# A change to a kernel

A Trainium2 kernel in raw Bass. Each change is traced through the code before it is run; then its result is given, and at the end why.

## The inputs

From the reference program:

~~~python
D_MODEL = 1024
BATCH = 1
SEQ = 512
DEPTH = 1
DEC_BATCH = 8
DEC_SEQ = 8
PAST_LEN = 4096
PAGE_SIZE = 128
N_META = 16
D_LRU = 1024
LRU_BLOCKS = 16
LRU_BW = D_LRU // LRU_BLOCKS
LRU_CONV = 4
LRU_C = 8.0
ML_HEADS = 4
D_ML = 1024
ML_DH = D_ML // ML_HEADS
MLSTM_CHUNK = 64
D_FF = 2816
FFN_CONV = 3
N_IN = D_LRU + 4 * D_ML + 2 * ML_HEADS + 2 * D_MODEL
EPS = 1e-6
kernel_name = "hawk_mlstm_parallel_gated_convffn_step"
~~~

The reference program's inputs, by name, type and shape:

~~~text
x_prompt: float32 [1, 512, 1024]
x_sample: float32 [8, 8, 1024]
state_lru_conv: float32 [1, 8, 3, 1024]
state_lru_h: float32 [1, 8, 1024]
state_mlstm_C: float32 [1, 8, 4, 256, 256]
state_mlstm_n: float32 [1, 8, 4, 256]
state_mlstm_m: float32 [1, 8, 4]
state_ffn_conv: float32 [1, 8, 2, 5632]
meta_tokens: float32 [16, 1024]
norm1_g: float32 [1, 1024]
w_in: float32 [1, 1024, 7176]
b_in: float32 [1, 7176]
lru_conv_w: float32 [1, 4, 1024]
lru_conv_b: float32 [1, 1024]
lru_w_r: float32 [1, 16, 64, 64]
lru_b_r: float32 [1, 1024]
lru_w_i: float32 [1, 16, 64, 64]
lru_b_i: float32 [1, 1024]
lru_lambda: float32 [1, 1024]
mlstm_head_g: float32 [1, 1024]
w_branch_a: float32 [1, 1024, 1024]
w_branch_b: float32 [1, 1024, 1024]
w_out: float32 [1, 1024, 1024]
norm2_g: float32 [1, 1024]
w_up: float32 [1, 1024, 5632]
ffn_conv_w: float32 [1, 3, 5632]
ffn_conv_b: float32 [1, 5632]
w_down: float32 [1, 2816, 1024]
final_g: float32 [1024]
~~~

## The kernel

This version passes the check below. Parts that the changes do not touch are left out, as marked.

~~~python
import numpy as np
import concourse.bass as bass
from concourse import mybir
from contextlib import ExitStack
F32 = mybir.dt.float32
F32R = mybir.dt.float32r
ALU = mybir.AluOpType
ACT = mybir.ActivationFunctionType
AX = mybir.AxisListType
ds = bass.ds
D = 1024
P = 128
# ... lines 13 to 29 left out
UPT = 2 * FF // P
# ... lines 31 to 91 left out
def proj_slot(h, n):
    return TILES["proj", h, n] % 2 if h else (T_HEAD0 + n) % 2
def main_tile(g):
    if g < 16:
        return T_U + g
    return TILES["proj", 0, g - 16] if g < 24 else T_WA + g - 24
TW = TT * P
PAIR = 2 * LS
VW = DH + 1
VE = DH + 2
SPILL = (2, 6, 7)
def his(h, what, c=0):
    if c == 0:
        return 11 * h + ("values", "probs").index(what) + 1
    return 11 * h + 3 * c + ("state", "probs", "queries").index(what)
def lows(h, what, c=0):
    if c == 0:
        return 15 * h + ("values", "probs", "keys").index(what) + 1
    return 15 * h + 4 * c + ("state", "probs", "keys", "queries").index(what)
ORDER = (0, 2, 4, 6, 1, 3, 5, 7)
NKW, NZ = TT + 2, TT + NB
C_SLOTS = NB
def z_of_keys(kappa):
    h, j = divmod(kappa, NKW)
    return NZ * h + (j + 1 if j < TT else TT + 4 * (j - TT + 1))
T_WB = T_NEXT
T_OUT = T_WB + 8
T_FFN = T_OUT + 8
FC_SET = P // 18
FC = -(-UPT // FC_SET)
TB = 4 * T
SLOT = 4 * HK * P
WS = P + 16
LINE = 256
SHIFT = 192
UP0 = FW - 1
US0 = UP0 + SEQ
UG = FW - 1 + LS
UW_F = US0 + UG * NS
CV_N = SEQ + UG * NB
NPAIR = UPT // 2
QK = KT // 2
QN = QK * P
QT = (TD + 2) // 2 + 1
QS = T - QT - M0
UH_F = SEQ + UP0 - QS
GROUP, LAG, GROUPS = 4, 5, 6
RING = 7
def group_size(g):
    return min(GROUP, NPAIR - GROUP * g)
def down_at(i):
    g, step = divmod(i - LAG, GROUP)
    return (g, 2 * step) if 0 <= g < GROUPS - 2 and i < NPAIR else None
def weight_order():
# ... lines 146 to 161 stand in the diff
    yield "T4", NPAIR - 1
    yield "D", g0, 1
    yield "D", g0, 2
    for m in range(3):
        yield "D", g1, m
    for m in range(3, 8):
        yield "D", g0, m
        yield "D", g1, m
PIECES = tuple(weight_order())
UNIT = {key: n for n, key in enumerate(PIECES)}
DOWN = tuple(key for key in PIECES if key[0] == "D")
DOWN_AT = {key: n for n, key in enumerate(DOWN)}
QUARTER = {"B11": 0, "B21": 1, "T1": 2, "B22": 3, "T3": 4}
X_FIRST = {"B11": 1, "T3": 2}
X_LATER = {"B21": 1, "T1": 2, "T2": 3, "T4": 4, "B22": 5}
def x_count(op, k):
    return 2 * k + X_FIRST[op] if op in X_FIRST else 2 * QK + 5 * k + X_LATER[op]
FINAL = 8 * (GROUPS - 2)
PE_ONCE = {name: n + 1 for n, name in enumerate(("rms_turned", "gate_psum", "gate_summed", "lc_done", "gt_done", "n_turned", "ssum_done", "fc_done"))}
ACT_ONCE = {name: n + 1 for n, name in enumerate(("rms_copied", "lam_exp", "gate_copied", "gate_evicted", "gate_exp", "lc_ready", "guard_ready", "n_ready", "frms", "fc_evicted"))}
def pair_in(i):
# ... lines 183 to 189 stand in the diff
    return SPLIT_AT[key]
def unit_done(*key):
    return T_FFN + UNIT[key] + 1
def down_out_count(n):
    return T_FFN + n
# ... lines 195 to 207 stand in the diff
    yield "T2", 0
    yield "T4", 0
    for i in range(NPAIR + 1):
        if 0 < i < NPAIR:
            yield "T4", i
        if i + 1 < NPAIR:
            yield "T3", i + 1
        if i + 1 < NPAIR:
            yield "T1", i + 1
        if i + 1 < NPAIR:
            yield "T2", i + 1
def copy_order():
    for i in range(NPAIR + 1):
        if i < NPAIR:
            yield "P1", i
        if i < NPAIR:
            yield "P5", i
        if i < NPAIR:
            yield "P2", i
def tap_order():
    for i in range(NPAIR + 1):
        if i:
            yield "gate", i - 1
        if i:
            yield "value", i - 1
def numbered(keys):
    return {key: n + 1 for n, key in enumerate(keys)}
ADDED = numbered(key for key in sum_order() if key[0] != "C21")
SCALED = numbered(sum_order())
READY = numbered(key for key in sum_order() if key[0] in ("C21", "C22"))
WEIGHT_SUM = numbered(weight_sum_order())
COPIED = numbered(copy_order())
TAPPED = numbered(tap_order())
class Chain:
    def __init__(self, eng, sem):
        self.eng, self.sem, self.base, self.n = eng, sem, 0, 0
    def __call__(self, ins):
        ins.then_inc(self.sem, 1)
        self.n += 1
        return ins
    def wait(self):
        self.eng.wait_ge(self.sem, self.base + self.n)
    def link(self, ins):
        self(ins)
        self.wait()
    def loop(self, first, last, per, body):
        start = self.n
        with self.eng.Fori(first, last) as i:
            self.base = start + per * (i - first)
            self.n = 0
            body(i)
            assert self.n == per, (self.n, per)
        self.base, self.n = 0, start + per * (last - first)
def grouped(ap, g):
# ... lines 262 to 269 left out
def hybrid_layer(nc, a, o):
    w_in, b_in = a["w_in"][0], a["b_in"][0]
    ctx = ExitStack()
    with ctx:
# ... lines 274 to 390 left out
        s_one, s_two, s_five = sb("sum_one", [P, QT], r), sb("sum_two", [P, QT], r + 1184), sb("part_five", [P, QT], r + 2 * 1184)
# ... lines 392 to 394 left out
        later_sum = {op: sb(f"weight_sum_{op}", [P, QN], r + 4 * QN * n) for n, op in enumerate(("T2", "T4"))}
# ... lines 396 to 398 left out
        x_ops = ("B11", "T3", "B21", "T1", "T2", "T4", "B22")
# ... lines 400 to 416 left out
        def piece(key):
            if key[0] == "D":
                return dst[DOWN_AT[key] % 2][:, 0:P * group_size(key[1])]
            if key[0] in ("T2", "T4"):
                return later_sum[key[0]][:, :] if key[1] else fst[0][:, ("T2", "T4").index(key[0])]
# ... lines 422 to 501 left out
        def acc(i, op):
            return {"B21": acc_b, "T1": acc_c, "B22": acc_c}[op] if op in ("B21", "T1", "B22") else acc_a[i % 2]
# ... lines 504 to 513 left out
        piece_split_dve = sem("piece_split_dve")
        pair_loaded = [sem("pair_loaded0"), sem("pair_loaded1")]
        w_hi, w_lo, piece_rounded, piece_split = sem("w_hi"), sem("w_lo"), sem("piece_rounded"), sem("piece_split")
# ... lines 517 to 554 left out
        d_loaded, t_done, part_copied = [sem("d_loaded0"), sem("d_loaded1")], sem("t_done"), sem("part_copied")
        sum_added, sum_scaled, val_conv, hist_done = sem("sum_added"), sem("sum_scaled"), sem("val_conv"), sem("hist_done")
        up_ready, tap_done = sem("up_ready"), sem("tap_done")
# ... lines 558 to 575 left out
        def _(sp):
# ... lines 577 to 775 left out
                        for j in range(2):
                            store_blocks(j, kdram, k_stored, 4 * (h + 1))
                c_load(h, 6)
                c_load(h, 7)
                next_load(h, 0)
                if h + 1 < HEADS:
                    load_tokens(h + 1, kt[(h + 1) % 2][:, :, :], kdram, k_stored, kt_in[(h + 1) % 2])
                    sp.wait_ge(vt_in[h % 2], moved(h))
                    for j in range(2):
                        store_blocks(j, vdram, v_stored, 4 * (h + 1) + 2)
                sp.wait_ge(z_evicted, NZ * h + TT)
                sp.dma_start(o["p_mlstm_C"][0, 0, h].rearrange("(i p) v -> p i v", p=P), cp[h % 2][:, :, 0:DH]
                             ).then_inc(cp_out, 16)
                if h + 1 == HEADS:
                    sp.wait_ge(x_spill, 48)
                    sp.dma_start(merged[:, SPILL[0]:SPILL[2], M0:], mdram).then_inc(x_spill, 16)
                for idx in range(4):
                    c_store(h, idx)
                next_load(h, 1)
                if h + 1 < HEADS:
                    load_tokens(h + 1, vt[(h + 1) % 2][:, :, 0:DH], vdram, v_stored, vt_in[(h + 1) % 2])
                if h + 1 < HEADS:
                    for idx in range(4):
                        c_load(h + 1, idx)
                for idx in range(4, 8):
                    c_store(h, idx)
                if h + 2 < HEADS:
                    c_load(h + 1, 4)
                    c_load(h + 1, 5)
                    spread_load(h + 2)
            for j in (2, 3):
                sp.wait_ge(w_lo, B_WB + j - 1)
                load(B_WB + j, (B_WB + j) % 2, wb, slice(P * j, P * j + P))
            sp.wait_ge(head_done, 2 * HEADS)
            sp.wait_ge(cp_out, 16 * HEADS)
            for n in range(C_SLOTS):
                sp.wait_ge(c_out[n], 16 * HEADS)
            sp.wait_ge(hb_lo, 8)
            sp.wait_ge(x_spill, 16)
            sp.wait_ge(rms_out, 16)
            sp.dma_start(flat(resid[:, :, :]), xdram).then_inc(x2_in, 16)
            for i in range(2, 4):
                for j in range(2):
                    b = B_WB + 2 * i + j
                    sp.wait_ge(w_lo, b - 1)
                    load(b, (B_WB + j) % 2, wb, slice(256 * i + 128 * j, 256 * i + 128 * j + P))
                if i == 2:
                    sp.dma_start(rrow[:, :], rdram.rearrange("(o t) -> o t", o=1)[:, 0:T].to_broadcast([P, T])
                                 ).then_inc(x2_in, 16)
            sp.wait_ge(act_once, ACT_ONCE["n_ready"])
            sp.dma_start(o["p_mlstm_n"].rearrange("l b h (i p) -> (l b h i) p", p=P), n_rows[0:8, :]).then_inc(n_out, 16)
            sp.dma_start(o["s_mlstm_n"].rearrange("l b h (i p) -> (l b h i) p", p=P), n_rows[8:72, :]).then_inc(n_out, 16)
            w_up, w_down = a["w_up"][0], a["w_down"][0]
            def load_pair(i):
# ... lines 830 to 838 stand in the diff
            def load_down(g, m):
                n = DOWN_AT["D", g, m]
                if n >= 2:
                    sp.wait_ge(piece_split, split_done(*DOWN[n - 2]))
                sp.dma_start(dst[n % 2][:, 0:P * group_size(g)].rearrange("p (k m) -> p k m", m=P),
                             w_down.rearrange("(k p) m -> p k m", p=P)[:, GROUP * g:GROUP * g + group_size(g), P * m:P * m + P]
                             ).then_inc(d_loaded[n % 2], 16)
            for f in range(8):
                if f == 4:
                    sp.wait_ge(m_done, 8)
                    load_pair(0)
                b = B_OUT + f
                sp.wait_ge(w_lo, b - 1)
                load(b, b % 2, a["w_out"][0], slice(P * f, P * f + P))
            sp.wait_ge(sq_added, 8)
            sp.wait_ge(x2_lo, x_count("B22", QK - 1))
            load_pair(1)
            for i in range(1, NPAIR):
                d = down_at(i + 1)
                if d:
                    load_down(*d)
                if i + 1 < NPAIR:
                    load_pair(i + 1)
                if d:
                    load_down(d[0], d[1] + 1)
            sp.wait_ge(n_out, 32)
            for key in DOWN[FINAL:]:
                load_down(key[1], key[2])
            def fc_store(j):
                def blocks(rows_):
                    c = rows_.rearrange("r (ft c) -> r ft c", c=P)
                    return c[:, j:UPT:FC_SET]
                n, r0 = len(range(j, UPT, FC_SET)), 18 * j
                sp.dma_start(blocks(o["p_ffn_conv"][0, 0]), fout[r0:r0 + 2, 0:n]).then_inc(f_out, 16)
                sp.dma_start(blocks(o["s_ffn_conv"][0].rearrange("b j c -> (b j) c")), fout[r0 + 2:r0 + 18, 0:n]
                             ).then_inc(f_out, 16)
            def store_feature(m):
                sp.wait_ge(y_turned, m + 1)
                for a_ in range(4):
                    d0 = P * m + 32 * a_
                    sp.dma_start(ydram.rearrange("(b t) d -> t b d", t=32)[:, :, d0:d0 + 32],
                                 y_blocks[m % 3][32 * a_:32 * a_ + 32, :].rearrange("p (b f) -> p b f", f=32)
                                 ).then_inc(y_stored[m % 3], 16)
            for m in range(4):
                store_feature(m)
            sp.wait_ge(act_once, ACT_ONCE["fc_evicted"])
            for m in range(4, 6):
                store_feature(m)
            for n in range(3):
                sp.wait_ge(y_stored[n], 16 * 4 * 2)
            sp.dma_start(y[:, 0:TT - 1, 0:6 * P], ydram[0:SEQ, 0:6 * P].rearrange("(i p) d -> p i d", p=P)
                         ).then_inc(y_in, 16)
            sp.dma_start(y[0:TD - SEQ, TT - 1, 0:6 * P], ydram[SEQ:TD, 0:6 * P]).then_inc(y_in, 16)
            for j in range(FC_SET):
# ... lines 893 to 905 left out
        def _(pool):
# ... lines 907 to 971 left out
            for n, key in enumerate(PIECES):
                if key[0] in SPLIT_BY_DVE:
                    continue
                pool.wait_ge(piece_rounded, rounded(*key))
                pool.tensor_tensor(in_blocks(flo[n % RING], key), packed(piece(key)),
                                   in_blocks(fhi[n % RING], key).bitcast(F32), ALU.subtract).then_inc(piece_split, 1)
        @block.scalar
        def _(act):
# ... lines 980 to 1295 left out
            def ahead(*key):
                if UNIT[key] + RING < len(PIECES):
                    piece_hi(UNIT[key] + RING)
# ... lines 1299 to 1303 left out
            for f in range(8):
# ... lines 1305 to 1309 left out
                if f < QK:
                    x_high("B11", k_, one, f)
                    act.activation(xsum[:, k_], two, ACT.Copy, scale=gain(f))
                    act.wait_ge(x2_sum, f + 1)
                    x_high("T3", k_, xdiff[:, :], f)
                else:
                    n = QK + 3 * k_
                    x_high("B21", k_, one, f)
                    act.wait_ge(x2_sum, n + 1)
                    x_high("T1", k_, xsum[:, k_])
                    act.wait_ge(x2_sum, n + 2)
                    x_high("T2", k_, xdiff[:, :])
                    x_high("T4", k_, two, f)
                    act.wait_ge(x2_sum, n + 3)
                    x_high("B22", k_, xfour[:, :])
                if f:
                    act.wait_ge(sq_added, f)
                act.activation(xsq[:, :], resid[:, f, M0:], ACT.Square).then_inc(xsq_done, 1)
                if f == 4:
                    piece_hi(0)
                    piece_hi(1)
                elif f == 6:
                    piece_hi(2)
                    piece_hi(3)
            act.wait_ge(tile_done, T_OUT + 8)
            act.wait_ge(w_lo, B_FFN)
            for n in range(4, RING):
                if n == 5:
                    act.wait_ge(pe_once, PE_ONCE["ssum_done"])
                    act.activation(rbc[:, :], of(wide[1], M0), ACT.Sqrt, scale=1.0 / D, bias=eps).then_inc(act_once, 1)
                piece_hi(n)
            hist = cols[:, C_FC:C_FC + P * NB].rearrange("p (b c) -> p b c", c=P)
            def history(i, j):
                ft = i + UPT // 2 * j
                if i:
                    act.wait_ge(gate_conv if j else val_conv, i)
                act.activation(grouped(up[:, j, US0:UW_F - UG], UG)[:, :, 0:FW - 1], hist[:, :, ft:ft + UPT + 1:UPT], ACT.Copy
                               ).then_inc(hist_done, 1)
            def part_one(i):
                act.wait_ge(tile_done, unit_done("B11", i))
                if i:
                    act.wait_ge(sum_added, ADDED["C11", i - 1])
                act.activation(s_one[:, 0:QS], acc(i, "B11")[:, 0:QS], ACT.Copy).then_inc(part_copied, 1)
            def part_five(i):
                act.wait_ge(tile_done, unit_done("T1", i))
                if i:
                    act.wait_ge(sum_added, ADDED["C22", i - 1])
                act.activation(s_five[:, :], acc(i, "T1"), ACT.Copy).then_inc(part_copied, 1)
            def part_two(i):
                act.wait_ge(tile_done, unit_done("T2", i))
                if i:
                    act.wait_ge(sum_added, ADDED["C12", i - 1])
                act.activation(s_two[:, 0:QS], acc(i, "T2")[:, 0:QS], ACT.Copy).then_inc(part_copied, 1)
            def first_tap(i, j):
                ft = i + UPT // 2 * j
                act.wait_ge(up_ready, READY["C22" if j else "C21", i])
                act.wait_ge(hist_done, 2 * i + 2)
                if i:
                    act.wait_ge(g_lo if j else prod_done, i)
                act.activation(cv[j], up[:, j, 0:CV_N], ACT.Identity,
                               scale=cols[:, C_FCW[0] + ft:C_FCW[0] + ft + 1], bias=cols[:, C_FCB + ft:C_FCB + ft + 1]
                               ).then_inc(tap_done, 1)
            def gelu(i):
                act.wait_ge(gate_conv, i + 1)
                act.activation(cv[1], cv[1], ACT.Gelu_apprx_tanh).then_inc(gelu_done, 1)
            def product_hi(i):
                g, k_ = divmod(i, GROUP)
                act.wait_ge(prod_done, i + 1)
                if g >= 2:
                    act.wait_ge(tile_done, unit_done("D", g - 2, 7))
                act.activation(gh[g % 2][:, k_, 0:SEQ], cv[1][:, 0:SEQ], ACT.Copy).then_inc(g_hi, 1)
                act.activation(gh[g % 2][:, k_, SEQ:], sample_product, ACT.Copy).then_inc(g_hi, 1)
            history(0, 0)
            history(0, 1)
            for i in range(NPAIR):
                d = down_at(i)
                part_one(i)
# ... lines 1387 to 1410 stand in the diff
                    history(i, 1)
            def square(m):
                act.wait_ge(tile_evicted, down_out_count(FINAL + m + 1))
                if m >= 3:
                    act.wait_ge(fin_acc, m - 2)
                act.activation((facc if m == 0 else fsq[1 + m % 2])[:, META:T], resid[:, m, META:], ACT.Square
                               ).then_inc(fin_sq, 1)
                act.wait_ge(fin_sq, m + 1)
                act.activation(resid[:, m, META:], resid[:, m, META:], ACT.Copy,
                               scale=cols[:, C_FG + m:C_FG + m + 1]).then_inc(fin_gain, 1)
            i, g0, g1 = NPAIR - 1, GROUPS - 2, GROUPS - 1
            first_tap(i, 1)
            ahead("D", g0, 0)
            gelu(i)
            ahead("T4", i)
            first_tap(i, 0)
            ahead("D", g0, 1)
            ahead("D", g0, 2)
            product_hi(i)
            ahead("D", g1, 0)
            ahead("D", g1, 1)
            square(0)
            ahead("D", g1, 2)
            square(1)
            ahead("D", g0, 3)
            square(2)
            ahead("D", g1, 3)
            ahead("D", g0, 4)
            square(3)
            full = UPT // FC_SET
            rest = 18 * (UPT - FC_SET * full)
            act.wait_ge(pe_once, PE_ONCE["fc_done"])
            st(act.activation(flat(fout[:, 0:full]), bank2(0)[0:18 * FC_SET, 0:P * full], ACT.Copy))
            st.wait()
            act.activation(fout[0:rest, full], bank2(0)[0:rest, P * full:P * full + P], ACT.Copy
                           ).then_inc(act_once, 1)
            for m in range(4, 7):
                square(m)
            act.activation(misc[:, 205:206], eps, ACT.Sqrt)
            act.wait_ge(fin_acc, 5)
            for n, (t0, t1) in enumerate(((META, CUT), (CUT, T))):
                act.wait_ge(fin_first, n + 1)
                act.activation(fsq[2][:, t0:t1], resid[:, 7, t0:t1], ACT.Square).then_inc(fin_sq, 1)
            def root(n):
                i0, i1 = (0, 2) if n == 0 else (2, TT)
                act.wait_ge(fin_sum, n + 1)
                act.activation(rmsf[:, i0:i1], fsum[n], ACT.Sqrt, scale=1.0 / D, bias=eps).then_inc(fin_root, 1)
            root(0)
            for i in range(TT):
                n = P if i < TT - 1 else TD - SEQ
                if i == 2:
                    root(1)
                act.wait_ge(fin_rms, 1 if i < 2 else 2)
# ... lines 1464 to 1466 left out
        def _(dve):
# ... lines 1468 to 1936 left out
            def weight_sum_two(i):
                w = fst[i % 2]
                dve.wait_ge(t_done, WEIGHT_SUM["T1", i])
                if i == 0:
                    dve.wait_ge(piece_split, split_done("B11", 0))
                elif i == 1:
                    dve.wait_ge(tile_done, T_OUT + 8)
                else:
                    dve.wait_ge(piece_split, split_done("T2", i - 1))
                tt(piece(("T2", i)), w[:, 2], w[:, 3], ALU.subtract).then_inc(t_done, 1)
            def weight_sum_four(i):
                dve.wait_ge(t_done, WEIGHT_SUM["T2", i])
                if i == 0:
                    dve.wait_ge(piece_split, split_done("B21", 0))
                elif i > 1:
                    dve.wait_ge(piece_split, split_done("T4", i - 1))
                tt(piece(("T4", i)), fst[i % 2][:, 1], piece(("T2", i)), ALU.add).then_inc(t_done, 1)
# ... lines 1954 to 1964 left out
            for f in range(8):
# ... lines 1966 to 1971 left out
                if f < QK:
                    tt(xdiff[:, :], one, two, ALU.subtract).then_inc(x2_sum, 1)
                    x_low("B11", k_, one, f)
                    x_low("T3", k_, xdiff[:, :], f)
                else:
                    n = QK + 3 * k_
                    dve.wait_ge(x2_hi, x_count("T3", k_))
# ... lines 1979 to 1983 left out
                    x_low("B21", k_, one, f)
                    x_low("T1", k_, xsum[:, k_])
                    x_low("T2", k_, xdiff[:, :])
                    x_low("T4", k_, two, f)
                    dve.wait_ge(x2_sum, n + 3)
                    x_low("B22", k_, xfour[:, :])
# ... lines 1990 to 2011 left out
            def weight_low(*key):
                n = UNIT[key]
                dve.wait_ge(piece_rounded, rounded(*key))
                tt(in_blocks(flo[n % RING], key), packed(piece(key)), in_blocks(fhi[n % RING], key).bitcast(F32), ALU.subtract
                   ).then_inc(piece_split_dve, 1)
# ... lines 2017 to 2022 left out
            def sum_one_one(i):
                b = acc(i, "B21")[:, 0:QS]
                dve.wait_ge(part_copied, COPIED["P1", i])
                dve.wait_ge(tile_done, unit_done("B21", i))
                tt(b, s_one[:, 0:QS], b, ALU.add).then_inc(sum_added, 1)
                dve.wait_ge(sum_added, ADDED["C11", i])
                if i:
                    dve.wait_ge(val_conv, i)
                tt(up[:, 0, 0:QS], b, rbc[:, 0:QS], ALU.mult).then_inc(sum_scaled, 1)
            def sum_one_two(i):
                c = acc(i, "B22")[:, 0:QS]
                dve.wait_ge(part_copied, COPIED["P2", i])
                dve.wait_ge(tile_done, unit_done("B22", i))
                tt(c, s_two[:, 0:QS], c, ALU.add).then_inc(sum_added, 1)
                dve.wait_ge(sum_added, ADDED["C12", i])
                if i:
                    dve.wait_ge(gate_conv, i)
                tt(up[:, 1, 0:QS], c, rbc[:, 0:QS], ALU.mult).then_inc(sum_scaled, 1)
            def second_half(i, j, z):
                st(tt(up[:, j, QS:US0], z[:, 0:UH_F], rtwo[:, 0:UH_F], ALU.mult))
                ins = tt(sample_rows(up[:, j])[:, :, FW - 1:], grouped(z[:, UH_F:QT], LS), grouped(rtwo[:, UH_F:QT], LS),
                         ALU.mult)
                ins.then_inc(sum_scaled, 1)
                dve.wait_ge(sum_scaled, SCALED["C22" if j else "C21", i])
                last_rows(i, j)
            def sum_two_two(i):
                b = acc(i, "B21")
                dve.wait_ge(part_copied, COPIED["P5", i])
                dve.wait_ge(tile_done, unit_done("T3", i))
                dve.wait_ge(sum_scaled, SCALED["C11", i])
                tt(b, s_five[:, :], acc(i, "T3"), ALU.add).then_inc(sum_added, 1)
                dve.wait_ge(sum_added, ADDED["C22", i])
                second_half(i, 1, b)
            def two_one(i):
                dve.wait_ge(tile_done, unit_done("T4", i))
                second_half(i, 0, acc(i, "T4"))
            def other_taps(i, j):
                ft, U, c_ = i + UPT // 2 * j, up[:, j], cv[j]
                w = [cols[:, C_FCW[m] + ft:C_FCW[m] + ft + 1] for m in range(FW)]
                dve.wait_ge(tap_done, TAPPED["gate" if j else "value", i])
                st.link(mul_add(c_, U[:, 1:1 + CV_N], w[1], c_))
                mul_add(c_, U[:, 2:2 + CV_N], w[2], c_).then_inc(gate_conv if j else val_conv, 1)
            def sample_conv(c_):
                return bass.AP(c_.tensor, c_.offset + US0, [c_.ap[0], [UG, NB], [1, LS]])
            def product(i):
                dve.wait_ge(gelu_done, i + 1)
                dve.wait_ge(val_conv, i + 1)
                st(tt(grouped(sample_product, LS), sample_conv(val_taps[:, :]), sample_conv(cv[1]), ALU.mult))
                st.wait()
                tt(cv[1][:, 0:SEQ], cv[0][:, 0:SEQ], cv[1][:, 0:SEQ], ALU.mult).then_inc(prod_done, 1)
            def product_lo(i):
                g, k_ = divmod(i, GROUP)
                dve.wait_ge(g_hi, 2 * i + 1)
                st(tt(gl[g % 2][:, k_, 0:SEQ], cv[1][:, 0:SEQ], gh[g % 2][:, k_, 0:SEQ].bitcast(F32), ALU.subtract))
                st.wait()
                dve.wait_ge(g_hi, 2 * i + 2)
                tt(gl[g % 2][:, k_, SEQ:], sample_product, gh[g % 2][:, k_, SEQ:].bitcast(F32), ALU.subtract).then_inc(g_lo, 1)
            def down_evict(g, m):
                dve.wait_ge(tile_done, unit_done("D", g, m))
                tt(resid[:, m, META:], of_down(down_out(g, m), META), resid[:, m, META:], ALU.add).then_inc(tile_evicted, 1)
            st.wait()
# ... lines 2084 to 2114 stand in the diff
            product(i - 1)
            product_lo(i - 1)
            for m in range(7):
                down_evict(GROUPS - 1, m)
                if m == 0:
                    for b_ in (facc, fsq[2], f7):
                        st(dve.memset(b_[:, 0:META], 0.0))
                        st(dve.memset(b_[:, T:FIN], 0.0))
                    st.wait()
                if m >= 2:
                    accumulate(m - 1)
                if m < 6:
                    dve.wait_ge(fin_gain, m + 1)
                    if m > 2:
                        dve.wait_ge(y_stored[m % 3], 16 * 4)
                    dve.transpose(y_blocks[m % 3][:, :], resid[:, m, META:]).then_inc(y_turned, 1)
            z = down_out(GROUPS - 1, 7)
            accumulate(6)
            dve.wait_ge(tile_done, unit_done("D", GROUPS - 1, 7))
            for t0, t1 in ((META, CUT), (CUT, T)):
                tt(resid[:, 7, t0:t1], of_down(z, t0, t1), resid[:, 7, t0:t1], ALU.add).then_inc(fin_first, 1)
            for n, (t0, t1) in enumerate(((META, CUT), (CUT, T))):
                dve.wait_ge(fin_first, n + 1)
                ts(f7[:, t0:t1], resid[:, 7, t0:t1], cols[:, C_FG + 7:C_FG + 8], None, ALU.mult).then_inc(fin_last, 1)
            dve.wait_ge(fin_sq, 9)
            dve.wait_ge(fin_acc, 6)
            tt(facc[:, CUT:T], facc[:, CUT:T], fsq[2][:, CUT:T], ALU.add).then_inc(fin_acc, 1)
            def inverse(n):
                i0, i1 = (0, 2) if n == 0 else (2, TT)
                dve.wait_ge(fin_root, n + 1)
                dve.reciprocal(rmsf[:, i0:i1], rmsf[:, i0:i1]).then_inc(fin_rms, 1)
            inverse(0)
            dve.wait_ge(y_in, 32)
            for i in range(TT):
                n = P if i < TT - 1 else TD - SEQ
                if i == 2:
                    inverse(1)
                dve.wait_ge(fin_rms, 1 if i < 2 else 2)
                ts(y[0:n, i, 0:6 * P], y[0:n, i, 0:6 * P], rmsf[0:n, i:i + 1], None, ALU.mult).then_inc(y_dve, 1)
        @block.tensor
        def _(pe):
            def begin(t):
                if not isinstance(t, int) or t >= 2:
                    pe.wait_ge(tile_evicted, t - 1)
            def split_product(z, slot, kn, xh_, xl_, wait_k=None, ks=None, weight=None, m0=0):
                wh, wl = weight or (whi[:, slot], wlo[:, slot])
                for kk in ks or range(kn):
                    if wait_k:
                        wait_k(kk)
                    for m, (w, x) in enumerate(((wh, xh_), (wh, xl_), (wl, xh_))):
                        for t0, t1 in halves(m0):
                            x_ = x[:, kk, t0:t1] if t0 else early(x, kk, t1)
                            last = pe.matmul(of(z, t0 or -2, t1), w[:, kk * WS:kk * WS + P], x_,
                                             start=kk == 0 and m == 0, stop=kk == kn - 1 and m == 2)
# ... lines 2169 to 2468 left out
                    mix(11)
                score(0)
                fill(h + 1, 0)
                for c in range(TT):
                    values(c)
                    if c < 4:
                        score(c + 1)
                        fill(h + 1, c + 1)
            for f in range(2):
                gemm(B_WB + f, T_WB + f, (B_WB + f) % 2, (T_WB + f) % 2, KT, xh, xl,
                     None if f else lambda kk: pe.wait_ge(hb_lo, kk + 1))
            pe.wait_ge(z_evicted, NZ * HEADS)
            pe.wait_ge(y_evicted, 5 * HEADS)
            pe.transpose(by[0:72, 0:P], nst[:, :, :].rearrange("p b n -> p (b n)"), ident[:, :]).then_inc(pe_once, 1)
            for f in range(2, 8):
                t = T_WB + f
                gemm(B_WB + f, t, (B_WB + f) % 2, t % 2, KT, xh, xl)
                if f == 4:
                    pe.wait_ge(act_once, ACT_ONCE["n_ready"])
            for f in range(8):
                gemm(B_OUT + f, T_OUT + f, (B_OUT + f) % 2, (T_OUT + f) % 2, KT, mh, ml,
                     None if f else lambda kk: pe.wait_ge(m_lo, kk + 1))
            def up_product(op, i, first):
                n, z = UNIT[op, i], acc(i, op)
                w, l = fhi[n % RING], flo[n % RING]
                pe.wait_ge(piece_split_dve if op in SPLIT_BY_DVE else piece_split, split_done(op, i))
                for kk in range(QK):
                    if i == 0:
                        pe.wait_ge(x2_lo, x_count(op, kk))
                    for m, (w_, x_) in enumerate(((w, fxh[op]), (w, fxl[op]), (l, fxh[op]))):
                        last = pe.matmul(z[:, 0:QT], w_[:, kk * WS:kk * WS + P], x_[:, kk], start=first and kk == 0 and m == 0,
                                         stop=kk == QK - 1 and m == 2, skip_group_check=True)
                last.then_inc(tile_done, 1)
            def down_product(g, m):
                n, z, kn = UNIT["D", g, m], down_out(g, m), group_size(g)
                w, l = fhi[n % RING], flo[n % RING]
                pe.wait_ge(piece_split, split_done("D", g, m))
                first, last_ = g < GROUPS - 1, g != GROUPS - 2
                for kk in range(kn):
                    pe.wait_ge(g_lo, GROUP * g + kk + 1)
                    for o_, (w_, x_) in enumerate(((w, gh[g % 2]), (w, gl[g % 2]), (l, gh[g % 2]))):
                        for t0, t1 in ((META, HALF_D), (HALF_D, T)):
                            last = pe.matmul(of_down(z, t0, t1), w_[:, kk * WS:kk * WS + P], x_[:, kk, t0 - META:t1 - META],
                                             start=first and kk == 0 and o_ == 0, stop=last_ and kk == kn - 1 and o_ == 2,
                                             skip_group_check=True)
                last.then_inc(tile_done, 1)
            for i in range(NPAIR):
                d = down_at(i)
                if i >= 2:
                    pe.wait_ge(sum_scaled, SCALED["C21", i - 2])
                up_product("B11", i, True)
                if i == 0:
                    pe.wait_ge(sq_added, 8)
# ... lines 2522 to 2536 stand in the diff
                    pe.wait_ge(tile_evicted, T_OUT + 8)
                up_product("T1", i, True)
                if i:
                    pe.wait_ge(sum_scaled, SCALED["C11", i - 1])
                    pe.wait_ge(sum_scaled, SCALED["C22", i - 1])
                else:
                    pe.wait_ge(tile_evicted, T_OUT + 8)
# ... lines 2544 to 2554 stand in the diff
            pe.wait_ge(tile_evicted, down_out_count(FINAL))
            down_product(g0, 0)
            pe.wait_ge(sum_added, ADDED["C22", i])
            up_product("T4", i, False)
            for block_ in ("C11", "C12", "C22"):
                pe.wait_ge(sum_scaled, SCALED[block_, i])
            down_product(g0, 1)
            pe.wait_ge(sum_scaled, SCALED["C21", i])
            down_product(g0, 2)
            for m in range(3):
                down_product(g1, m)
            for m in range(3, 8):
                pe.wait_ge(tile_evicted, down_out_count(FINAL + (1, 2, 3, 5, 4)[m - 3]))
                down_product(g0, m)
                down_product(g1, m)
                if m == 3:
                    pe.wait_ge(tile_evicted, down_out_count(FINAL + 3))
                    for n in range(FC):
                        ft, w_ = FC_SET * n, 18 * min(FC_SET, UPT - FC_SET * n)
                        last = pe.transpose(bank2(0)[0:w_, P * n:P * n + P],
                                            flast[:, ft:ft + w_ // 18].rearrange("p f r -> p (f r)"), ident[:, :])
                    last.then_inc(pe_once, 1)
            def sums(buf, tiles, start=True, stop=True):
                for i in tiles:
                    z = fsum[0][:, i:i + 1] if i < 2 else fsum[1][:, i - 2:i - 1]
                    last = pe.matmul(z, buf[:, META + P * i:META + P * i + P], ones[:, 0:1], start=start and i in (0, 2),
                                     stop=stop, skip_group_check=True)
                return last
            def turn_out(i, f):
                n = P if i < TT - 1 else TD - SEQ
                t0 = META + P * i
                x_ = f7[:, t0:t0 + n] if f == 7 else resid[:, f, t0:t0 + n]
                return pe.transpose(final(i)[0:n, P * (f - 6):P * (f - 5)], x_, ident[:, :])
            pe.wait_ge(fin_acc, 6)
            pe.wait_ge(tile_evicted, down_out_count(FINAL + 7))
            sums(facc, range(2), stop=False)
            pe.wait_ge(fin_gain, 7)
            pe.wait_ge(act_once, ACT_ONCE["fc_evicted"])
            for i in range(4):
                turn_out(i, 6)
            pe.wait_ge(fin_sq, 8)
            sums(fsq[2], range(2), start=False).then_inc(fin_sum, 1)
            pe.wait_ge(fin_last, 1)
            turn_out(0, 7).then_inc(fin_turned, 1)
            turn_out(1, 7).then_inc(fin_turned, 1)
            pe.wait_ge(fin_acc, 7)
            sums(facc, range(2, TT)).then_inc(fin_sum, 1)
            pe.wait_ge(fin_first, 2)
            pe.wait_ge(fin_last, 2)
            turn_out(2, 7).then_inc(fin_turned, 1)
            turn_out(3, 7).then_inc(fin_turned, 1)
            turn_out(4, 6)
            turn_out(4, 7).then_inc(fin_turned, 1)
# ... lines 2608 to 2630 left out
~~~

## The check

Each version is built for the chip and then run in the instruction-level simulator with its race detector on. The run must end, and the outputs must be finite and agree with the reference within bounds. A version can fail by a data race, a semaphore race, a deadlock, NaN or inf, wrong values, a read of memory that it has not written, or a refusal by the build. The simulator fills memory that was never written with NaN and refuses most reads of bytes that still belong to an earlier tile.

## Change 1, to the kernel above

~~~diff
--- before.py
+++ after.py
@@ -146,16 +146,16 @@
     for i in range(NPAIR):
         d = down_at(i)
         yield "B11", i
+        if i:
+            yield "T4", i - 1
         if d:
             yield "D", *d
-        if i:
-            yield "T4", i - 1
         yield "T1", i
         yield "B21", i
         yield "T2", i
-        yield "B22", i
         if d:
             yield "D", d[0], d[1] + 1
+        yield "B22", i
         yield "T3", i
     g0, g1 = GROUPS - 2, GROUPS - 1
     yield "D", g0, 0
@@ -183,7 +183,7 @@
     return 32 * (i // 2 + 1)
 def rounded(*key):
     return UNIT[key] + 1
-SPLIT_BY_DVE = ("B22", "T3",)
+SPLIT_BY_DVE = ()
 SPLIT_AT = {key: n + 1 for n, key in enumerate(key for key in PIECES if key[0] not in SPLIT_BY_DVE)}
 SPLIT_AT.update({key: n + 1 for n, key in enumerate(key for key in PIECES if key[0] in SPLIT_BY_DVE)})
 def split_done(*key):
@@ -195,13 +195,13 @@
 def sum_order():
     for i in range(NPAIR + 1):
         if i:
-            yield "C22", i - 1
-        if i:
             yield "C21", i - 1
         if i < NPAIR:
+            yield "C11", i
+        if i < NPAIR:
+            yield "C22", i
+        if i < NPAIR:
             yield "C12", i
-        if i < NPAIR:
-            yield "C11", i
 def weight_sum_order():
     yield "T3", 0
     yield "T1", 0
@@ -830,9 +830,8 @@
                 if i >= 2:
                     if i == 2:
                         sp.wait_ge(piece_split, split_done("T4", 0))
-                    sp.wait_ge(piece_split, split_done("B21", i - 2))
+                    sp.wait_ge(piece_split, split_done("T3", i - 2))
                     sp.wait_ge(t_done, WEIGHT_SUM["T4", i - 2])
-                    sp.wait_ge(piece_split_dve, split_done("T3", i - 2))
                 for q0, c0 in ((0, P * i), (2, FF + P * i)):
                     sp.dma_start(fst[i % 2][:, q0:q0 + 2].rearrange("p q (k m) -> p (q k) m", m=P),
                                  w_up.rearrange("(k p) m -> p k m", p=P)[:, :, c0:c0 + P]).then_inc(pair_loaded[i % 2], 16)
@@ -1387,24 +1386,22 @@
                 if i:
                     first_tap(i - 1, 1)
                 ahead("B11", i)
+                part_five(i)
                 if i:
+                    ahead("T4", i - 1)
+                    first_tap(i - 1, 0)
                     gelu(i - 1)
+                part_two(i)
                 if d:
                     ahead("D", *d)
-                if i:
-                    ahead("T4", i - 1)
-                part_five(i)
-                if i:
-                    first_tap(i - 1, 0)
-                part_two(i)
                 ahead("T1", i)
                 ahead("B21", i)
                 ahead("T2", i)
                 if i:
                     product_hi(i - 1)
-                ahead("B22", i)
                 if d:
                     ahead("D", d[0], d[1] + 1)
+                ahead("B22", i)
                 ahead("T3", i)
                 if i:
                     history(i, 0)
@@ -2084,31 +2081,27 @@
             for i in range(NPAIR):
                 d = down_at(i)
                 if i:
-                    sum_two_two(i - 1)
+                    other_taps(i - 1, 1)
                     weight_sum_four(i)
-                weight_low("B22", i)
-                if i:
-                    other_taps(i - 1, 1)
                 if i + 1 < NPAIR:
                     weight_sums(i + 1)
-                weight_low("T3", i)
+                if i:
+                    two_one(i - 1)
                 if d:
                     down_evict(*d)
-                if i:
-                    two_one(i - 1)
                 if i + 1 < NPAIR:
                     weight_sum_two(i + 1)
                 if i:
                     other_taps(i - 1, 0)
                     product(i - 1)
-                sum_one_two(i)
+                sum_one_one(i)
                 if i:
                     product_lo(i - 1)
                 if d:
                     down_evict(d[0], d[1] + 1)
-                sum_one_one(i)
+                sum_two_two(i)
+                sum_one_two(i)
             i = NPAIR
-            sum_two_two(i - 1)
             other_taps(i - 1, 1)
             two_one(i - 1)
             other_taps(i - 1, 0)
@@ -2522,15 +2515,15 @@
                     for t0, t1 in halves(M0):
                         last = pe.matmul(of(wide[1], t0, t1), ones[:, :], rbc[:, t0 - M0:t1 - M0], start=True, stop=True)
                     last.then_inc(pe_once, 1)
+                if i:
+                    pe.wait_ge(sum_added, ADDED["C22", i - 1])
+                    up_product("T4", i - 1, False)
                 if d:
                     if d == (0, 0):
                         pe.wait_ge(act_once, ACT_ONCE["frms"])
                     else:
                         pe.wait_ge(tile_evicted, down_out_count(8 * d[0] + d[1]))
                     down_product(*d)
-                if i:
-                    pe.wait_ge(sum_added, ADDED["C22", i - 1])
-                    up_product("T4", i - 1, False)
                 if i:
                     pe.wait_ge(sum_scaled, SCALED["C12", i - 1])
                 else:
@@ -2544,11 +2537,11 @@
                 up_product("B21", i, True)
                 pe.wait_ge(part_copied, COPIED["P1", i])
                 up_product("T2", i, False)
-                pe.wait_ge(part_copied, COPIED["P5", i])
-                up_product("B22", i, False)
                 if d:
                     pe.wait_ge(tile_evicted, down_out_count(8 * d[0] + d[1] + 1))
                     down_product(d[0], d[1] + 1)
+                pe.wait_ge(part_copied, COPIED["P5", i])
+                up_product("B22", i, False)
                 pe.wait_ge(part_copied, COPIED["P2", i])
                 up_product("T3", i, False)
             i, g0, g1 = NPAIR - 1, GROUPS - 2, GROUPS - 1
~~~

### Trace

1. Hunks in order.
- `weight_order`: `T4, i-1` moves ahead of the first `D`, and the second `D` ahead of `B22`. This renumbers `UNIT`, the `fhi`/`flo` ring slots and the `tile_done` counts.
- `SPLIT_BY_DVE = ()`: Pool now splits `B22` and `T3`, so `piece_split` counts grow.
- `sum_order`: now `C21 i-1, C11 i, C22 i, C12 i`. This touches `ADDED`, `SCALED` and `READY`, hence `sum_added`, `sum_scaled` and `up_ready`.
- `load_pair`: waits on `piece_split` for `T3, i-2`; the `piece_split_dve` and `B21` waits go.
- ACT loop: `part_five`, `first_tap(i-1,0)`, `gelu`, `part_two` and the `ahead` calls are reordered (`cv`, `up`, `s_five`, `s_two`).
- DVE loop: `weight_low` goes; `sum_two_two(i)` moves into trip i, between `sum_one_one(i)` and `sum_one_two(i)` (`up`, acc_b, acc_c).
- PE loop: `T4` precedes the first down product, and the second down product precedes `B22`.

2. Do the ring orders agree? With downs, PE issues B11 i, T4 i-1, D, T1, B21, T2, D, B22, T3. `weight_order` yields the same nine, and ACT's `ahead` calls run in the same sequence. Without downs there are seven units, still in one order. The slot of unit n is n % 7 on every engine. At i=0 the units are B11, T1, B21, T2, B22, T3, numbers 0 to 5, and T4 0 follows B11 1 as number 7. The last trip keeps its tail. The orders match.

3. Who splits `B22` and `T3` now? The Pool loop skips only keys in `SPLIT_BY_DVE`, so it takes every piece. `up_product` picks `piece_split` for them. `SPLIT_AT` then equals UNIT+1, and the second update adds nothing. `load_pair(i)` overwrites `fst[i % 2]` after the split of `T3, i-2`. In unit order that follows B11, T1, B21, T2 and B22 of i-2; T4 i-2 comes later but reads `later_sum`, whose making is covered by the `t_done` wait. `T4, 0` lives in `fst[0]` and has its own wait at i=2. Nothing is lost with `piece_split_dve`.

4. Do the DVE sums match their numbers? Trip 0: C11 0, C22 0, C12 0. Trip 1: C21 0, C11 1, C22 1, C12 1. The DVE calls are `two_one(i-1)`, `sum_one_one(i)`, `sum_two_two(i)`, `sum_one_two(i)`. `SCALED` gives C11 0=1, C22 0=2, C12 0=3, C21 0=4, C11 1=5. `ADDED` gives 1, 2, 3, then C11 1=4. After the loop `two_one(NPAIR-1)` takes the last number. Waits on these counts name the right instruction.

5. Can PE or ACT wait for ever? Trip 1: `part_five(1)` needs T1 1. PE issues it after B11 1, T4 0 (needs C22 0, done by DVE in trip 0) and the wait for C12 0, also trip 0. `first_tap(0,0)` needs C21 0, which needs T4 0. `part_two(1)` needs T2 1, which needs P1 1, already issued. DVE's `product(0)` needs `gelu(0)`, which precedes `part_two(1)` on ACT. Middle trip i=5: down (0,0) needs `g_lo` 4, from `product_lo(3)` in DVE trip 4. Weight T1 5 is four units past B11 5, inside the lookahead of 7. No printed wait closes a cycle; the inside of `piece_hi` is left out.

6. Are the PSUM reuses covered? B22 accumulates onto acc_c after `COPIED["P5", i]`; T3 goes onto acc_a after P2. T4 i-1 goes onto acc_a[(i-1)%2] after `ADDED["C22", i-1]`, which has read T3. T1 i starts acc_c after SCALED C12 i-1. B21 i starts acc_b after C11 and C22 of i-1. These hold.

7. Does `sum_two_two(i)` now overwrite `up[:, 1]` under a reader? It writes from QS on without its own wait for `gate_conv` i. But `product(i-1)` earlier on DVE waits `gelu_done` i, and `gelu(i-1)` waited `gate_conv` i, which `other_taps(i-1,1)` raises. Ordered.

8. Is `up[:, 1]` complete when the gate's first tap reads it? `first_tap(i,1)` reads `up[:, j, 0:CV_N]`, columns 0 to QS included, after `act.wait_ge(up_ready, READY["C22" if j else "C21", i])`. Columns 0 to QS of half 1 are written by `sum_one_two(i)`: `tt(up[:, 1, 0:QS], c, rbc[:, 0:QS], ALU.mult).then_inc(sum_scaled, 1)`. Before the change C12 preceded C22, and `second_half` waited `sum_scaled` at C22's number, so that write was finished first. Now C22 precedes C12.

9. Numbers for pair 0. `READY` counts C22 0=1, C21 0=2, C22 1=3. DVE trip 0: `sum_two_two(0)` waits `sum_scaled` 2 and calls `last_rows(0, 1)`. Only afterwards does DVE issue `sum_one_two(0)`, which raises `sum_scaled` to 3. The body of `last_rows` and the increments of `up_ready` are left out. Could the increment sit later? Each C22 count needs one increment, and `READY` is keyed by C21/C22, whose common path is `second_half` and its `last_rows`; `sum_one_two` prints none. Counting from C21 0 instead would hang `other_taps(0,1)`, which precedes `two_one(0)` on DVE and waits for this tap.

10. Does another wait order C12 0 before ACT's `first_tap(0,1)` in trip 1? Its own waits are `hist_done` 2 and, for i=0, nothing more. Before it `part_one(1)` waits `tile_done` for B11 1 and `sum_added` at C11 0=1. PE reaches B11 1 after T3 0, whose last wait is P2 0; B11 1 has no `sum_scaled` wait at i=1. The C12 0 wait stands on PE before T1 1, and `part_five(1)` that would carry it comes after the tap on ACT. `part_two(1)` waits ADDED C12 0, later still. For a middle pair `g_lo` i concerns the previous product, finished before C22 i. In the last trip `first_tap(NPAIR-1,1)` stands after the loop, again behind only C22's `up_ready`. Nothing closes it.

11. Value half for comparison: C11 i precedes C21 i, and `two_one` comes a trip later, so `first_tap(i,0)` is covered.

12. Weighing. The ring, counts, PSUM reuse and progress hold on the printed lines. The fault is in the gate half: ACT reads `up[:, 1, 0:QS]` while DVE's C12 write to the same SBUF bytes is unordered with it, for every pair and first at pair 0. The missing edge exists on every schedule. If the tap does run first at pair 0 it would also see stale or unwritten columns, but the unordered pair ranks first. The forecast is a data race report on `up`.

Verdict before the run: it fails with a data race (chance of passing: 4 in 100).

### Result

The version failed with a data race.

~~~text
RaceCondition: Single-core race (core 0)
WRITE(up_156) without proper synchronization with prior op READ(up_156) which is Activation instruction #452, but this WRITE is only synchronized with Activation instructions through #445.
Prior Instruction I-2630 : ACT Activation wait:S[hist_done]>=2 out=[dt.float32@bank_set:[[2048, 128], [1, 592]]] in=[dt.float32@up_156_set+604:[[1208, 128], [1, 592]], dt.float32@cols_190_set+342:[[1920, 128], [1, 1]], dt.float32@cols_190_set+406:[[1920, 128], [1, 1]], 0] func=ActivationFunctionType.Identity  update:S[tap_done]++1
Current Instruction I-5280 : DVE TensorTensor wait:S[sum_added]>=3 out=[dt.float32@up_156_set+604:[[1208, 128], [1, 288]]] in=[dt.float32@ring_set+512:[[2048, 128], [1, 288]], dt.float32@rstd_136_set:[[578, 128], [1, 288]]] op=AluOpType.mult  update:S[sum_scaled]++1
~~~

## Trying a fix

Step 8 found this: I-2630 is `first_tap(0, 1)` reading `up[:, 1]` (592 columns), and I-5280, waiting `sum_added` 3, is C12 0 writing its first 288. C12 must again precede C22 in both `sum_order` and DVE, so `second_half`'s existing wait covers it.

~~~diff
--- before.py
+++ after.py
@@ -200,7 +200,7 @@
             yield "C11", i
         if i < NPAIR:
+            yield "C12", i
+        if i < NPAIR:
             yield "C22", i
-        if i < NPAIR:
-            yield "C12", i
 def weight_sum_order():
     yield "T3", 0
@@ -2100,6 +2100,6 @@
                 if d:
                     down_evict(d[0], d[1] + 1)
+                sum_one_two(i)
                 sum_two_two(i)
-                sum_one_two(i)
             i = NPAIR
             other_taps(i - 1, 1)
~~~

Pair 0 becomes C11=1, C12=2, C22=3, so `up_ready` for C22 follows the C12 write, for every pair. PE issues B22 before T3, and T3 waits for P2 but not for C12 or C22 of its pair, so the swap adds no cycle; `gate_conv` and C11 waits still precede the writes to `up` and acc_b. The counts move in table and code alike. What remains is a second fault in left-out lines, such as `piece_hi` or `weight_sums`, now that Pool splits every piece. Chance of passing: 86 in 100.

The patched version passed the check.

The pass confirms that C12 before C22 removes the race and that the swap neither deadlocks nor spoils a count; the patched version was not run on a chip. The patch cures the fault. It gives up only the change's order of C22 ahead of C12: `sum_two_two(i)` stays in trip i, and PE issues B22 before T3 anyway. A wait in `first_tap` for `sum_scaled` at C12 would be another place to mend.

## Why change 1 failed

The deciding rule comes from the Trainium skill's overview page: engines run in parallel and only semaphores order them, and unsynced access to the same memory is a real hazard. Before the change C12 0 was number 1 in `SCALED` and C22 0 number 3, so the wait inside `second_half` protected the tap. A chip could feed the gate convolution stale columns (not run).

The trace in hindsight. The forecast was right, and by the real cause. Steps 8 to 10 decided it.

Step 5 is false in one count: "Weight T1 5 is four units past B11 5". The order is B11 5, T4 4, D, T1 5, so it is three units past. The lookahead of 7 still covers it.

Step 10 is false in one clause: P2 0 is not the last wait of T3 0, since `up_product` then waits for the split weight and for `x2_lo`. Neither is a wait for C12 0, so the finding stands.

Step 9 inferred the place of the `up_ready` increment from the left-out `last_rows`; the result settles that it does not cover C12. Step 5 left `piece_hi` open; the pass of the patched version settles for the simulator that nothing there hangs.

To carry over. When blocks that fill one buffer are reordered on an engine, check that the block whose count releases the reader is still the last one written, or that the reader is ordered after the other blocks by another wait. A semaphore number that used to imply the other block may now precede it.
